# A change to a kernel

A Trainium2 kernel in raw Bass. Each change is traced through the code before it is run; then its result is given, and at the end why.

## The inputs

From the reference program:

~~~python
D_MODEL = 2048
BATCH = 1
SEQ = 256
DEPTH = 1
ATTN_HEADS = 16
ATTN_HEAD_DIM = 128
ATTN_W = ATTN_HEADS * ATTN_HEAD_DIM
SSM_HEADS = 32
SSM_HEAD_DIM = 64
SSM_W = SSM_HEADS * SSM_HEAD_DIM
MIX_W = ATTN_W + SSM_W
SSM_GROUPS = 8
SSM_HEADS_PER_GROUP = SSM_HEADS // SSM_GROUPS
SSM_STATE = 128
CONV_WIDTH = 5
CONV_DIM = SSM_W + 2 * SSM_GROUPS * SSM_STATE
CHUNK = 128
IN_W = 3 * ATTN_W + SSM_W + CONV_DIM + 2 * SSM_HEADS
DILATED_PATTERNS = ((128, 1), (512, 4), (2048, 16))
BLK = 64
NUM_BUCKETS = 32
MAX_DISTANCE = 1024
NEG_INF = -1e30
D_FF = 4 * D_MODEL
EPS = 1e-6
kernel_name = "hybrid_dilated_attn_ssd_block"
_drawn_inputs = setup_inputs
def setup_inputs(seed: int = 0) -> dict:
    key = jax.random.key(seed)
    ks = jax.random.split(key, 20)
    f32 = jnp.float32
    nrm = lambda k, shape, s: jax.random.normal(k, shape, f32) * s
    dt0 = jnp.exp(jax.random.uniform(ks[8], (DEPTH, 2, SSM_HEADS), f32,
                                     math.log(1e-3), math.log(1e-1)))
    return {
        "x": nrm(ks[0], (BATCH, SEQ, D_MODEL), 1.0),
        "norm_mix_g": 1.0 + nrm(ks[1], (DEPTH, D_MODEL), 0.02),
        "w_in": nrm(ks[2], (DEPTH, D_MODEL, IN_W), D_MODEL ** -0.5),
        "q_norm_g": 1.0 + nrm(ks[3], (DEPTH, ATTN_HEAD_DIM), 0.02),
        "k_norm_g": 1.0 + nrm(ks[4], (DEPTH, ATTN_HEAD_DIM), 0.02),
        "rel_bias": nrm(ks[5], (NUM_BUCKETS, ATTN_HEADS), 0.5),
        "conv_w": nrm(ks[6], (DEPTH, CONV_WIDTH, CONV_DIM), CONV_WIDTH ** -0.5),
        "conv_b": nrm(ks[7], (DEPTH, CONV_DIM), 0.01),
        "dt_bias": dt0 + jnp.log(-jnp.expm1(-dt0)),
        "a_log": jnp.log(jax.random.uniform(ks[9], (DEPTH, 2, SSM_HEADS), f32, 1.0, 16.0)),
        "d_skip": 1.0 + nrm(ks[10], (DEPTH, SSM_HEADS), 0.1),
        "ssd_norm_g": 1.0 + nrm(ks[11], (DEPTH, SSM_W), 0.02),
        "w_out": nrm(ks[12], (DEPTH, MIX_W, D_MODEL), MIX_W ** -0.5),
        "norm_mlp_g": 1.0 + nrm(ks[13], (DEPTH, D_MODEL), 0.02),
        "w_up": nrm(ks[14], (DEPTH, D_MODEL, D_FF), D_MODEL ** -0.5),
        "w_down": nrm(ks[15], (DEPTH, D_FF, D_MODEL), D_FF ** -0.5),
    }
def setup_inputs(seed=0):
    import zlib
    import numpy as np
    out = dict(_drawn_inputs(seed))
    spreads = {}
    factors = {'norm_mix_g': 2.921,
     'q_norm_g': 8.0,
     'k_norm_g': 8.0,
     'conv_b': 5.512,
     'ssd_norm_g': 4.533,
     'norm_mlp_g': 3.404}
    for name, (base, spread) in spreads.items():
        noise = np.random.default_rng([zlib.crc32(name.encode()), seed]).standard_normal(out[name].shape)
        drawn = base * np.exp(spread * noise) if base else spread * noise
        out[name] = __import__('jax').numpy.asarray(drawn.astype(out[name].dtype))
    for name, factor in factors.items():
        out[name] = (out[name] * factor).astype(out[name].dtype)
    return out
~~~

## The kernel

This version passes the check below. Parts that the changes do not touch are left out, as marked.

~~~python
import math
from contextlib import ExitStack
import numpy as np
import concourse.bass as bass
from concourse import mybir
P = 128
SEQ, D_MODEL = 256, 2048
HEADS, HEAD_DIM = 16, 128
SSM_HEADS, GROUPS = 32, 8
PER_GROUP = SSM_HEADS // GROUPS
BUCKETS = 32
EPS = 1e-6
PATTERNS = ((128, 1), (512, 4), (2048, 16))
TT = SEQ // P
# ... lines 15 to 18 left out
X_SPLIT = 1280
WIN = 3 * CH
# ... lines 21 to 28 stand in the diff
    nb = BUCKETS // 2
    max_exact = nb // 2
# ... lines 31 to 42 left out
def build(nc, x, norm_mix_g, w_in, q_norm_g, k_norm_g, rel_bias, conv_w, conv_b, dt_bias, a_log,
# ... lines 44 to 46 left out
    ds = bass.ds
# ... lines 48 to 56 left out
    decay_rows = nc.dram_tensor("decay_rows", [64, SEQ], f32).ap()
    with ctx:
# ... lines 59 to 61 left out
        top = [end - 4 * words]
        def place(name, shape, dt=f32, at=None):
            size = 4 * int(np.prod(shape[1:]))
            offset = top[0] if at is None else at
            if at is None:
                top[0] += (size + 31) // 32 * 32
                assert top[0] <= end, (name, top[0], end)
            return nc.alloc_sbuf_tensor_at(name, shape, dt, offset=offset)
# ... lines 70 to 73 left out
        cat_base = top[0]
# ... lines 75 to 78 left out
        raw_at = [top[0] + 4 * KC * UNIT * j for j in range(CH)]
        raw = [place(f"raw{j}", [P, KC, UNIT]) for j in range(CH)]
# ... lines 81 to 88 stand in the diff
        small = place("small", [P, 48])
        halfneg = place("halfneg", [P, 8])
# ... lines 91 to 96 stand in the diff
        rowsA = place("rowsA", [P, P], at=cat_base + 24576)
        rowsB = place("rowsB", [114, P], at=cat_base + 25088)
# ... lines 99 to 103 left out
        rs_diag = place("rs_diag", [P, TT, P], at=phase + 25600)
        xg = [place(f"xg{i}", [P, KC, SEQ], at=phase + 2048 * i) for i in range(2)]
        def at_of(cursor, size):
            offset = cursor[0]
            cursor[0] += size
            return offset
        lo1 = [cat_base + 32768]
        dt_raw = place("dt_raw", [P, KT, 64], at=at_of(lo1, 4096))
        dt_hi = place("dt_hi", [P, KT, 64], f32r, at=at_of(lo1, 4096))
        dt_lo = place("dt_lo", [P, KT, 64], f32r, at=at_of(lo1, 4096))
        lo2 = [cat_base + 32768]
        lo3 = [cat_base]
# ... lines 116 to 131 stand in the diff
        zs = place("zs", [P, 4, SEQ], at=at_of(hi1, 4096))
        conv_in = place("conv_in", [P, 2, 4, SEQ + 4], at=at_of(hi1, 8320))
        assert hi1[0] <= end, (hi1[0], end)
        conv = place("conv", [P, 4, SEQ], at=at_of(lo3, 4096))
        conv_t = place("conv_t", [P, 4, SEQ], at=at_of(lo3, 4096))
        xbc = place("xbc", [P, 4, SEQ], at=at_of(lo3, 4096))
# ... lines 138 to 163 left out
        psum = ctx.enter_context(nc.psum_tensor("psum", [P, 8, UNIT], f32))
        M0, M1 = psum[:, 6, :], psum[:, 7, :]
        def bank_pair(n):
            return psum[:, 2 * n:2 * n + 2, :]
        def tiles(n):
            return bank_pair(n).rearrange("p b (t s) -> p (b t) s", t=2)
        def sem(name):
            return ctx.enter_context(nc.semaphore(name))
        raw_in = [sem(f"raw_in{j}") for j in range(CH)]
        hi_ready, lo_dve, chunk_used = sem("hi_ready"), sem("lo_dve"), sem("chunk_used")
        x_in_s = [sem(f"x_in{t}") for t in range(TT)]
        table_in, ones_rounded, sq_high, sq_low = (sem(n) for n in ("table_in", "ones_rounded", "sq_high", "sq_low"))
        rows_in, relw_in, col_in, dtw_in, dskip_in = (sem(n) for n in (
            "rows_in", "relw_in", "col_in", "dtw_in", "dskip_in"))
        consts, pool_masks = sem("consts"), sem("pool_masks")
        x_sq, x_sq_dve, x_ms, x_rs, rs_diagonal, rs_spread, rs_row_in = (sem(n) for n in (
            "x_sq", "x_sq_dve", "x_ms", "x_rs", "rs_diagonal", "rs_spread", "rs_row_in"))
        params_t, params_ready, rel_done, rel_copied, rel_stored = (sem(n) for n in (
            "params_t", "params_ready", "rel_done", "rel_copied", "rel_stored"))
        xt_done, xg_ready, xh_ready, xl_ready = (sem(n) for n in ("xt_done", "xg_ready", "xh_ready", "xl_ready"))
# ... lines 184 to 198 stand in the diff
        bias_in = [sem(f"bias_in{i}") for i in range(2)]
        qk_transposed, qkT_ready, scores, logits, neg_max, probs, recip, p_normed = (sem(n) for n in (
            "qk_transposed", "qkT_ready", "scores", "logits", "neg_max", "probs", "recip", "p_normed"))
        qkT_high, pT_high = sem("qkT_high"), sem("pT_high")
        p_transposed, pT_ready, pv_done, att_hi, att_lo = (sem(n) for n in (
            "p_transposed", "pT_ready", "pv_done", "att_hi", "att_lo"))
        xres_in, added, squared_mid, mid_step = sem("xres_in"), sem("added"), sem("squared_mid"), sem("mid_step")
        relu_done, relu_squared, hid_hi_s, hid_lo_s, down_added, out_stored = (sem(n) for n in (
            "relu_done", "relu_squared", "hid_hi_s", "hid_lo_s", "down_added", "out_stored"))
        block = ctx.enter_context(nc.Block())
        def positive(count):
            return not isinstance(count, int) or count > 0
# ... lines 211 to 216 left out
        def _(sp):
# ... lines 218 to 228 left out
            def ssd_window(w, m):
                for s in range(WIN):
                    r, j = divmod(s, CH)
                    if r < 2:
# ... lines 233 to 235 left out
                        if m is None and s == 5:
                            sp.dma_start(dt_raw[:, :, :], w_in_v[:, :, COL_DT:COL_DT + 64]).then_inc(dtw_in, 16)
                            sp.dma_start(dtcol[:, 0:1], dt_bias[0].rearrange("d (h o) -> (d h) o", o=1)).then_inc(col_in, 16)
                            sp.dma_start(dtcol[:, 1:2], a_log[0].rearrange("d (h o) -> (d h) o", o=1)).then_inc(col_in, 16)
                            sp.dma_start(dskip_all[:, :], d_skip[0:1, :].broadcast_to([P, SSM_HEADS])).then_inc(dskip_in, 16)
# ... lines 241 to 243 left out
            def load_decay(g):
                src = decay_rows.rearrange("(d h) s -> d h s", d=2)[:, ds(PER_GROUP * g, PER_GROUP), :]
# ... lines 246 to 260 stand in the diff
                    sp.wait_ge(logits, 4 * g + h + 1)
                    sp.dma_start(bias_t[h % 2][:, :].rearrange("p (o j) -> p o j", o=1),
                                 rel_tiles[:, ds(4 * g + h, 1), :]).then_inc(bias_in[h % 2], 16)
            def att_window(a, m, g):
                for s in range(WIN):
                    r, j = divmod(s, CH)
                    load(12 + 3 * a + r, j, [in_cols(j, (COL_Q, COL_K, COL_V)[r] + UNIT * a)])
                    if m is not None:
                        decay_loads(s, None, m)
                    if g is not None:
                        load_bias(s, g)
# ... lines 272 to 314 left out
        def _(pool):
            pool.memset(ident[:, :], 1.0).then_inc(consts, 1)
            pool.memset(ones[:, :], 1.0).then_inc(consts, 1)
            pool.memset(halfneg[:, :], -0.5).then_inc(consts, 1)
            pool.memset(relw[:, :], 1.0).then_inc(consts, 1)
            pool.memset(one_row[:, :], 1.0).then_inc(consts, 1)
            pool.memset(prefix[:, :, 0:1], 0.0).then_inc(consts, 1)
            pool.memset(conv_in[:, :, :, 0:2], 0.0).then_inc(consts, 1)
            pool.memset(conv_in[:, :, :, SEQ + 2:SEQ + 4], 0.0).then_inc(consts, 1)
            pool.memset(dtcol[:, 3:4], 1.0).then_inc(consts, 1)
            pool.memset(mask[:, :, :], 1.0).then_inc(consts, 1)
            pool.wait_ge(consts, 10)
            pool.memset(dtcol[0:32, 3:4], -1.0).then_inc(consts, 1)
# ... lines 328 to 355 stand in the diff
            act.dma_start(relw[0:BUCKETS, :], rel_bias).then_inc(relw_in, 16)
            act.wait_ge(table_in, 1)
            act.wait_ge(x_in_s[0], 16)
            act.activation(squares_act[:, :], x_in[:, 0, :], ACT.Square, accum_out=small[:, 0:1]).then_inc(x_sq, 1)
            act.wait_ge(x_in_s[1], 16)
            act.wait_ge(x_sq, 1)
            act.activation(squares_act[:, X_SPLIT:], x_in[:, 1, X_SPLIT:], ACT.Square, accum_out=small[:, 44:45]).then_inc(x_sq, 1)
            def x_high(R):
                r = R % 8
                act.wait_ge(xg_ready, R + 1)
                act.activation(actT_hi[:, KC * r:KC * r + KC, :], xg[R % 2][:, :, :], ACT.Copy).then_inc(xh_ready, 1)
            def high(U, j):
                act.wait_ge(raw_in[j], 48 * (U + 1))
                act.activation(w_hi[j][:, :, :], raw[j][:, :, :], ACT.Copy).then_inc(hi_ready, 1)
            def high_ahead(U0, s):
                n, j = divmod(s + LEAD, CH)
                high(U0 + n, j)
# ... lines 373 to 419 stand in the diff
                    act.wait_ge(qk_ss, n)
                act.activation(sq_tmp[:, :, :], bank_pair(i), ACT.Square).then_inc(qk_sq, 1)
            def v_copy(a):
                act.wait_ge(chunk_used, WIN * (5 + a))
                act.wait_ge(att_lo, 4 * a + 1)
                act.activation(v_hi[:, :, :], bank_pair(2), ACT.Copy).then_inc(v_high, 1)
            def att_slot(s, g):
                for h in range(4):
                    H = 4 * g + h
# ... lines 429 to 433 left out
                    if s == 6 + 4 * h:
                        act.wait_ge(neg_max, H + 1)
                        for t in range(TT):
                            ins = act.activation(prob[h % 2][:, t, :], prob[h % 2][:, t, :], ACT.Exp,
                                                 bias=soft[:, h % 2, 1, t:t + 1], accum_out=soft[:, h % 2, 2, t:t + 1])
# ... lines 439 to 461 left out
            for s in range(CH - LEAD, WIN):
# ... lines 463 to 466 left out
                if s == 7:
                    act.wait_ge(dt_step, 2)
                    act.activation(dtv["e"][:, :], dtv["e"][:, :], ACT.Exp, scale=-1.0).then_inc(dt_act, 1)
                if s == 8:
                    act.wait_ge(rel_stored, 16)
# ... lines 472 to 504 stand in the diff
                        if s == 2:
                            v_copy(g)
                        att_slot(s, g)
                    if s == 10:
                        qk_square(2 * a, 0, a)
                    if s == 18:
                        qk_square(2 * a + 1, 1, a)
# ... lines 512 to 561 left out
        def _(dve):
            tt_, ts_, stt_ = dve.tensor_tensor, dve.tensor_scalar, dve.scalar_tensor_tensor
# ... lines 564 to 567 left out
            dve.tensor_tensor_reduce(out=squares_dve[:, 0:X_SPLIT], in0=x_in[:, 1, 0:X_SPLIT], in1=x_in[:, 1, 0:X_SPLIT],
                                     scale=1.0, scalar=0.0, op0=ALU.mult, op1=ALU.add,
# ... lines 570 to 603 left out
            def x_low(R):
                r = R % 8
                dve.wait_ge(xh_ready, R + 1)
                tt_(actT_lo[:, KC * r:KC * r + KC, :], xg[R % 2][:, :, :],
                    actT_hi[:, KC * r:KC * r + KC, :].bitcast(f32), ALU.subtract).then_inc(xl_ready, 1)
            def low(U, j):
                dve.wait_ge(hi_ready, CH * U + j + 1)
                tt_(w_lo[j][:, :, :], raw[j][:, :, :], w_hi[j][:, :, :].bitcast(f32), ALU.subtract).then_inc(lo_dve, 1)
# ... lines 612 to 660 stand in the diff
                    ins = stt_(gate_t[:, c, :], xbc[:, c, :], dskip[:, ds(2 * G + c, 1)],
                               M0[:, SEQ * c:SEQ * (c + 1)], ALU.mult, ALU.add)
                ins.then_inc(m0_free, 1)
                dve.wait_ge(m0_free, G + 2)
                dve.wait_ge(z_ready, m + 1)
# ... lines 666 to 681 stand in the diff
                dve.wait_ge(normed, G + 1)
                dve.wait_ge(ssd_hi, G + 1)
                for c in range(2):
                    k = ds(KT + 2 * G + c, 1)
                    ins = stt_(cat_lo[:, k, :], gate_n[:, c:c + 1, :], parB[:, ds(96 + 2 * G + c, 1)],
                               cat_hi[:, k, :].bitcast(f32), ALU.mult, ALU.subtract)
                ins.then_inc(ssd_lo, 1)
# ... lines 689 to 723 stand in the diff
                sq = sq_tmp[:, :, :].rearrange("p t (h e) -> p (t h) e", e=HEAD_DIM)
                dve.tensor_reduce(qk_s[:, 0, :], sq, axis=AX.X, op=ALU.add).then_inc(qk_ss, 1)
                dve.wait_ge(qk_ss, n + 1)
                ts_(qk_s[:, 1, :], qk_s[:, 0, :], 1.0 / HEAD_DIM, EPS, ALU.mult, ALU.add).then_inc(qk_ms, 1)
            def qk_norm(n, i, a):
                dve.wait_ge(qk_rs, n + 1)
                if positive(4 * a):
# ... lines 731 to 734 left out
            def att_slot(s, g):
# ... lines 736 to 738 left out
                for h in range(4):
                    H = 4 * g + h
# ... lines 741 to 826 left out
            def dt_sums():
# ... lines 828 to 830 left out
                F, B = slice(0, 32), slice(32, 64)
                for c in range(TT):
                    ts_(dt_rows[F, c, :], prefix[F, c, 1:P + 1], -1.0, None, ALU.mult)
                    ts_(dt_rows[B, c, :], prefix[B, c, 0:P], -1.0, None, ALU.mult)
                    dve.tensor_copy(dt_rows[:, 3 + c, :], soft_dt[:, P * c:P * (c + 1)])
                ts_(dt_rows[F, 2, :], prefix[F, 0, 1:P + 1], -1.0, prefix[F, 0, P:P + 1], ALU.mult, ALU.add)
# ... lines 837 to 842 stand in the diff
                if 6 <= s < 9:
                    dt_softplus(s - 5)
                if s == 9:
# ... lines 846 to 865 stand in the diff
                    if g is not None:
                        att_slot(s, g)
                    for i in range(2):
                        if s == 10 + 8 * i:
                            qk_sum(2 * a + i)
                        if s == 12 + 8 * i:
                            qk_norm(2 * a + i, i, a)
# ... lines 873 to 941 left out
        def _(pe):
            def mm(o, lhsT, rhs, first, last, **kw):
                return pe.matmul(o, lhsT, rhs, start=first, stop=last, **kw)
# ... lines 945 to 967 left out
            def rows_round(R):
                r = R % 8
                bank = (M0, M1)[R % 2]
                if positive(R - 1):
                    pe.wait_ge(xg_ready, R - 1)
                for kk in range(KC):
                    for t in range(TT):
                        k = KC * r + kk
                        src = (x_in[:, t, P * k:P * k + P] if R < 8 else
# ... lines 977 to 1015 stand in the diff
                    if s == h:
                        pe.wait_ge(qk_normed, 2 * g + 2)
                        if h == 0:
                            pe.wait_ge(m0_free, 9)
                            pe.wait_ge(logits, 4 * g + 2)
                        if h == 1:
                            pe.wait_ge(m1_free, 9)
                            pe.wait_ge(att_lo, 4 * g + 1)
                        if h > 1:
                            pe.wait_ge(qkT_ready, H - 1)
# ... lines 1026 to 1058 left out
            pe.wait_ge(pool_masks, 1)
            pe.wait_ge(consts, 11)
            pe.wait_ge(rows_in, 128)
            pe.transpose(M0[:, 0:P], rowsA[:, :], ident[:, :])
            pe.transpose(M0[:, P:P + 114], rowsB[:, :], ident[0:114, 0:114]).then_inc(params_t, 1)
            pe.wait_ge(params_ready, 2)
            for R in range(3):
                if R == 0:
                    pe.wait_ge(x_in_s[0], 16)
# ... lines 1068 to 1077 stand in the diff
                pe.wait_ge(dt_lo_ready, 1)
                for k in range(KT):
                    for n, (w, a) in enumerate(((dt_hi, actT_lo), (dt_lo, actT_hi), (dt_hi, actT_hi))):
                        ins = mm(M0[0:64, 0:SEQ], w[:, k, :], a[:, k, :], k == 0 and n == 0, k == KT - 1 and n == 2)
                ins.then_inc(dt_done, 1)
            for s in range(WIN):
# ... lines 1084 to 1089 left out
                if s == 5:
                    pe.wait_ge(relw_in, 32)
                    pe.wait_ge(xg_ready, 8)
                    mm(M1[0:HEADS, :], relw[:, :], reltab[:, :], True, True).then_inc(rel_done, 1)
                if s == 6:
                    dt_unit()
                if s == 13:
                    pe.wait_ge(rel_copied, 1)
                    pe.wait_ge(dt_step, DT_STEPS)
# ... lines 1099 to 1104 stand in the diff
                    if j == 0:
                        if r < 2:
                            pe.wait_ge(xbc_in, 2 * (w - 1) + r + 1)
# ... lines 1108 to 1111 left out
            def att_window(a, m, g):
                for s in range(WIN):
                    r, j = divmod(s, CH)
                    if j == 0:
                        if m is not None:
                            pe.wait_ge((xbc_in, xbc_in, z_ready)[r], (7, 8, 4)[r])
                        elif r < 2:
                            pe.wait_ge(qk_normed, 2 * (a - 1) + r + 1)
                        else:
# ... lines 1121 to 1127 stand in the diff
                ssd_window(w, w - 1)
            att_window(0, 3, None)
            with pe.Fori(1, 4) as a:
                att_window(a, None, a - 1)
# ... lines 1132 to 1200 left out
~~~

## The check

Each version is built for the chip and then run in the instruction-level simulator with its race detector on. The run must end, and the outputs must be finite and agree with the reference within bounds. A version can fail by a data race, a semaphore race, a deadlock, NaN or inf, wrong values, a read of memory that it has not written, or a refusal by the build. The simulator fills memory that was never written with NaN and refuses most reads of bytes that still belong to an earlier tile.

## Change 1, to the kernel above

~~~diff
--- before.py
+++ after.py
@@ -21,8 +21,10 @@
 LEAD = 5
 COL_Q, COL_K, COL_V, COL_Z, COL_X = 0, 2048, 4096, 6144, 8192
 COL_B, COL_C, COL_DT = 10240, 11264, 12288
-GROUP_SLOT = (0, 12)
-CONV_SLOTS = {0: (0, 1), 1: (2,), 6: (3,), 7: (4,)}
+GROUP_SLOT = (-4, 8, 20)
+DECAY_SLOTS = {6: 0, 7: 1, 8: 2, 11: 3}
+CONV_SLOTS = {3: ((1, 0, 2),), 4: ((1, 2, 4),), 5: ((2, 0, 2),), 6: ((2, 2, 4), (3, 0, 2)), 7: ((3, 2, 4), (4, 0, 2)),
+              9: ((4, 2, 4),)}
 DT_STEPS = 21
 ROW = 384
 def t5_bucket(rel):
@@ -81,8 +83,9 @@
         w_lo = [place(f"w_lo{j}", [P, KC, UNIT], f32r, at=raw_at[j]) for j in range(CH)]
         w_hi = [place(f"w_hi{j}", [P, KC, UNIT], f32r) for j in range(CH)]
         ident = place("ident", [P, P])
+        ones_at = top[0]
         ones = place("ones", [P, P])
-        ones_r = place("ones_r", [P, P], f32r)
+        ones_r = place("ones_r", [P, P], f32r, at=ones_at)
         parA = place("parA", [P, P])
         parB = place("parB", [P, 114])
         gqk = place("gqk", [P, 1])
@@ -91,6 +94,7 @@
         dskip = place("dskip", [P, 16])
         dskip_all = place("dskip_all", [P, SSM_HEADS])
         tokp = place("tokp", [P, 5, 64])
+        tokn = place("tokn", [P, 2, 64])
         phase = top[0]
         x_in = place("x_in", [P, TT, D_MODEL], at=cat_base)
         squares_act = place("squares_act", [P, D_MODEL], at=cat_base + 16384)
@@ -116,16 +120,16 @@
         gate_t = place("gate_t", [P, 2, SEQ], at=at_of(lo2, 2048))
         gate = place("gate", [P, 2, SEQ], at=at_of(lo2, 2048))
         gate_sq = place("gate_sq", [P, 2, SEQ], at=at_of(lo2, 2048))
-        xtok = place("xtok", [P, TT, SEQ], at=at_of(lo2, 2048))
-        mean_sq = place("mean_sq", [P, SEQ], at=at_of(lo2, 1024))
-        log_ms = place("log_ms", [P, SEQ], at=at_of(lo2, 1024))
+        xdt_f = place("xdt_f", [P, TT, SEQ], at=at_of(lo2, 2048))
+        norm_diag = place("norm_diag", [P, TT, P], at=at_of(lo2, 1024))
         rnorm = place("rnorm", [P, SEQ], at=at_of(lo2, 1024))
-        newton = place("newton", [P, SEQ], at=at_of(lo2, 1024))
         sq_hi = place("sq_hi", [P, 2, SEQ], f32r, at=cat_base + 32768)
-        sq_lo = place("sq_lo", [P, 2, SEQ], f32r, at=lo2[0] - 3072)
+        sq_lo = place("sq_lo", [P, 2, SEQ], f32r, at=at_of(lo2, 2048))
+        norm_ms, norm_root = small[:, 32:34], small[:, 34:36]
         gate_n = gate_t
         hi1 = [phase + 4096]
-        mask = place("mask", [P, 6, P], at=at_of(hi1, 3072))
+        xdt_b = place("xdt_b", [P, TT, SEQ], at=at_of(hi1, 2048))
+        mask = place("mask", [P, 5, P], at=at_of(hi1, 2560))
         cbm = place("cbm", [P, 6, P], at=at_of(hi1, 3072))
         mix = [place(f"mix{i}", [P, 6, P], at=at_of(hi1, 3072)) for i in range(PER_GROUP)]
         decay = place("decay", [P, 2, PER_GROUP, SEQ], at=at_of(hi1, 8192))
@@ -184,15 +188,16 @@
         dt_hi_ready, dt_lo_ready, dt_done, dt_act, dt_step, dt_tok, decay_stored = (sem(n) for n in (
             "dt_hi_ready", "dt_lo_ready", "dt_done", "dt_act", "dt_step", "dt_tok", "decay_stored"))
         m0_free, m1_free = sem("m0_free"), sem("m1_free")
-        xbc_in, conv_step, conv_tanh, xbc_ready = (sem(n) for n in (
-            "xbc_in", "conv_step", "conv_tanh", "xbc_ready"))
+        xbc_in, conv_first, conv_step, conv_tanh, xbc_ready = (sem(n) for n in (
+            "xbc_in", "conv_first", "conv_step", "conv_tanh", "xbc_ready"))
         decay_in = sem("decay_in")
-        args_ready, decays_ready, scaled, mix_ready, y_done = (sem(n) for n in (
-            "args_ready", "decays_ready", "scaled", "mix_ready", "y_done"))
+        args_ready, decays_ready, mix_ready, y_done = (sem(n) for n in (
+            "args_ready", "decays_ready", "mix_ready", "y_done"))
         x_transposed, xtok_ready, cb_done, cb_masked = (sem(n) for n in (
             "x_transposed", "xtok_ready", "cb_done", "cb_masked"))
-        gated, gate_squared, norm_summed, ln_ready, rn_ready, newton_step, normed, ssd_hi, ssd_lo = (sem(n) for n in (
-            "gated", "gate_squared", "norm_summed", "ln_ready", "rn_ready", "newton_step", "normed", "ssd_hi", "ssd_lo"))
+        gated, gate_squared, norm_summed, ms_ready, root_ready, diag_ready, norm_spread, rn_ready = (sem(n) for n in (
+            "gated", "gate_squared", "norm_summed", "ms_ready", "root_ready", "diag_ready", "norm_spread", "rn_ready"))
+        normed, ssd_hi, ssd_lo = sem("normed"), sem("ssd_hi"), sem("ssd_lo")
         z_tanh, z_ready = sem("z_tanh"), sem("z_ready")
         qk_sq, qk_ss, qk_ms, qk_rs, qk_normed, v_high, v_low = (sem(n) for n in (
             "qk_sq", "qk_ss", "qk_ms", "qk_rs", "qk_normed", "v_high", "v_low"))
@@ -246,15 +251,15 @@
                 for d in range(2):
                     sp.dma_start(decay[:, d], src[d:d + 1].broadcast_to([P, PER_GROUP, SEQ])).then_inc(decay_in, 16)
             def decay_loads(s, w, m):
-                if s == 13 and m is not None:
-                    sp.wait_ge(args_ready, 8 * m + 4)
+                if s == 2 and m is not None:
+                    sp.wait_ge(decays_ready, 8 * m + 4)
                     load_decay(2 * m + 1)
-                if s == 23 and w is not None:
-                    if positive(w):
-                        sp.wait_ge(args_ready, 8 * w)
-                    else:
-                        sp.wait_ge(decay_stored, 32)
+                if s == 14 and m is not None and w is not None:
+                    sp.wait_ge(decays_ready, 8 * w)
                     load_decay(2 * w)
+                if s == 20 and m is None:
+                    sp.wait_ge(decay_stored, 32)
+                    load_decay(0)
             def load_bias(s, g):
                 if s in (10, 14, 18, 22):
                     h = (s - 10) // 4
@@ -328,28 +333,34 @@
             pool.wait_ge(consts, 11)
             pool.affine_select(out=ident[:, :], in_=ident[:, :], compare_op=ALU.is_equal, fill=0.0, base=0,
                                pattern=[[-1, P]], channel_multiplier=1).then_inc(pool_masks, 1)
-            for i in (0, 2):
-                pool.affine_select(out=mask[:, i, :], in_=mask[:, i, :], compare_op=ALU.is_ge, fill=0.0, base=0,
-                                   pattern=[[1, P]], channel_multiplier=-1).then_inc(pool_masks, 1)
-            for i in (3, 5):
+            for i in (1, 4):
                 pool.affine_select(out=mask[:, i, :], in_=mask[:, i, :], compare_op=ALU.is_ge, fill=0.0, base=0,
                                    pattern=[[-1, P]], channel_multiplier=1).then_inc(pool_masks, 1)
+            pool.affine_select(out=mask[:, 2, :], in_=mask[:, 2, :], compare_op=ALU.is_ge, fill=0.0, base=0,
+                               pattern=[[1, P]], channel_multiplier=-1).then_inc(pool_masks, 1)
             pool.wait_ge(x_ms, 1)
             pool.tensor_tensor(small[:, 4:6], small[:, 2:4], halfneg[:, 0:2], ALU.pow).then_inc(x_rs, 1)
             def qk_root(n):
                 pool.wait_ge(qk_ms, n + 1)
                 pool.tensor_tensor(qk_s[:, 2, :], qk_s[:, 1, :], halfneg[:, :], ALU.pow).then_inc(qk_rs, 1)
-            def att_window(a):
+            def norm_root_of(G):
+                pool.wait_ge(ms_ready, G + 1)
+                pool.tensor_tensor(norm_root, norm_ms, halfneg[:, 0:2], ALU.pow).then_inc(root_ready, 1)
+            with pool.Fori(1, 4) as w:
+                norm_root_of(2 * (w - 1))
+                norm_root_of(2 * (w - 1) + 1)
+            for n in range(2):
+                norm_root_of(6 + n)
+                qk_root(n)
+            with pool.Fori(1, 4) as a:
                 qk_root(2 * a)
                 qk_root(2 * a + 1)
-            att_window(0)
-            with pool.Fori(1, 4) as a:
-                att_window(a)
         @block.scalar
         def _(act):
             act.dma_start(x_in[:, 1, :].rearrange("p (n c) -> p n c", c=UNIT), x_v[:, 1]).then_inc(x_in_s[1], 16)
             act.wait_ge(consts, 2)
             act.activation(squares_act[:, 0:1], ones[:, 0:1], ACT.Square).then_inc(table_in, 1)
+            act.wait_ge(table_in, 1)
             act.activation(ones_r[:, :], ones[:, :], ACT.Copy).then_inc(ones_rounded, 1)
             act.dma_start(reltab[:, :], bias_table).then_inc(relw_in, 16)
             act.wait_ge(consts, 4)
@@ -373,47 +384,67 @@
             def xbc_copy(G, i, w):
                 act.wait_ge(chunk_used, WIN * w + CH * (i + 1))
                 if not isinstance(G, int) or G > 1:
-                    act.wait_ge(conv_step, 20 * (G - 1))
+                    act.wait_ge(conv_step, 16 * (G - 1))
                 act.wait_ge(consts, 8)
                 act.activation(conv_in[:, i, :, 2:2 + SEQ], tiles(i), ACT.Copy).then_inc(xbc_in, 1)
             def z_tanh_of(m):
                 act.wait_ge(chunk_used, WIN * (m + 1))
                 act.wait_ge(gated, 2 * m + 1)
                 act.activation(zs[:, :, :], tiles(2), ACT.Tanh, scale=0.5).then_inc(z_tanh, 1)
-            def head_exp(H, h):
+            def decays(G, h):
+                H, w = 4 * G + h, mix[h]
+                act.wait_ge(decay_in, 32 * (G + 1))
+                act.wait_ge(y_done, H + 1)
+                f, b = ds(H, 1), ds(32 + H, 1)
+                for k, (d, l, src, col) in enumerate(((1, 1, 1, b), (0, 1, 1, f), (1, 0, 0, b), (0, 0, 0, f))):
+                    ins = act.activation(w[:, 1 + k, :], decay[:, d, h, P * l:P * l + P], ACT.Relu,
+                                         bias=tokn[:, src, col], scale=-1.0)
+                ins.then_inc(args_ready, 1)
+                act.activation(w[:, 0, :], decay[:, 1, h, 0:P], ACT.Exp, bias=tokp[:, 2, b])
+                act.activation(w[:, 5, :], decay[:, 0, h, P:2 * P], ACT.Exp, bias=tokp[:, 2, f])
                 act.wait_ge(args_ready, H + 1)
-                act.activation(mix[h][:, :, :], mix[h][:, :, :], ACT.Exp).then_inc(decays_ready, 1)
+                act.activation(w[:, 1:5, :], w[:, 1:5, :], ACT.Exp, scale=-1.0).then_inc(decays_ready, 1)
+            def conv_first_of(G, i):
+                act.wait_ge(xbc_in, G + 1)
+                act.wait_ge(params_ready, 8)
+                if positive(G):
+                    act.wait_ge(xbc_ready, G)
+                for c in range(4):
+                    tile = 2 * G + c if c < 2 else (16 + G if c == 2 else 24 + G)
+                    ins = act.activation(conv[:, c, :], conv_in[:, i, c, 0:SEQ], ACT.Identity,
+                                         scale=parA[:, ds(tile, 1)], bias=parB[:, ds(32 + tile, 1)])
+                ins.then_inc(conv_first, 1)
             def conv_tanh_of(G):
-                act.wait_ge(conv_step, 20 * (G + 1))
+                act.wait_ge(conv_step, 16 * (G + 1))
                 act.activation(conv_t[:, :, :], conv[:, :, :], ACT.Tanh).then_inc(conv_tanh, 1)
+            def next_group(G, i, k):
+                if k == 2:
+                    conv_first_of(G, i)
+                if k in DECAY_SLOTS:
+                    decays(G, DECAY_SLOTS[k])
+                if k == 10:
+                    conv_tanh_of(G)
             def ssd_slot(s, m, more=True):
                 for i, o in enumerate(GROUP_SLOT):
                     G, k = 2 * m + i, s - o
-                    if k in (0, 1):
-                        for h in (2 * k, 2 * k + 1):
-                            head_exp(4 * G + h, h)
-                    if k == 2:
-                        act.wait_ge(x_transposed, G + 1)
-                        act.activation(xtok[:, :, :], M0.rearrange("p (t s) -> p t s", t=2), ACT.Copy)\
-                            .then_inc(xtok_ready, 1)
-                    if k == 8:
+                    if not 0 <= k < 16 or (i == 2 and not more):
+                        continue
+                    if k == 9:
                         act.wait_ge(gated, G + 2)
                         act.activation(gate_sq[:, :, :], gate[:, :, :], ACT.Square).then_inc(gate_squared, 1)
                         act.wait_ge(gate_squared, G + 1)
                         act.activation(sq_hi[:, :, :], gate_sq[:, :, :], ACT.Copy).then_inc(sq_high, 1)
-                    if k == 8 and (i == 0 or more):
-                        conv_tanh_of(G + 1)
-                    if k == 10:
-                        act.wait_ge(m1_free, G + 2)
-                        act.activation(log_ms[:, :], mean_sq[:, :], ACT.Ln).then_inc(ln_ready, 1)
-                        act.wait_ge(ln_ready, G + 1)
-                        act.activation(rnorm[:, :], log_ms[:, :], ACT.Exp, scale=-0.5).then_inc(rn_ready, 1)
-                    if k == 11:
+                    if k == 12:
+                        act.wait_ge(norm_spread, G + 1)
+                        act.activation(rnorm[:, :], M1[:, 0:SEQ], ACT.Copy).then_inc(m1_free, 1)
+                    if k == 13:
                         act.wait_ge(normed, G + 1)
                         for c in range(2):
                             ins = act.activation(cat_hi[:, ds(KT + 2 * G + c, 1), :], gate_n[:, c:c + 1, :], ACT.Copy,
                                                  scale=parB[:, ds(96 + 2 * G + c, 1)])
                         ins.then_inc(ssd_hi, 1)
+                    if i == 0 or (i == 1 and more):
+                        next_group(G + 1, 1 - i, k)
             def qk_square(n, i, a):
                 act.wait_ge(chunk_used, WIN * (4 + a) + CH * (i + 1))
                 if positive(n):
@@ -472,33 +503,39 @@
                     act.dma_start(rel_tiles.rearrange("p h j -> h p j"),
                                   bass.AP(rel_rows.tensor, P - 1, [[512, HEADS], [-1, P], [1, ROW]]))\
                         .then_inc(rel_stored, 16)
-                if s == 12:
+                if s == 11:
                     act.wait_ge(dt_step, 20)
                     act.dma_start(decay_rows[0:32, :].rearrange("h (c s) -> h c s", c=TT),
                                   prefix[0:32, :, 1:P + 1]).then_inc(decay_stored, 16)
                     act.dma_start(decay_rows[32:64, :].rearrange("h (c s) -> h c s", c=TT),
                                   prefix[32:64, :, 0:P]).then_inc(decay_stored, 16)
+                if s == 9:
+                    xbc_copy(0, 0, 0)
+                if s == 17:
+                    xbc_copy(1, 1, 0)
                 if s == 10:
-                    xbc_copy(0, 0, 0)
+                    conv_first_of(0, 0)
                 if s == 18:
-                    xbc_copy(1, 1, 0)
-                if s == GROUP_SLOT[1] + 8:
                     conv_tanh_of(0)
+                if s == 17:
+                    act.wait_ge(m1_free, 1)
+                if 17 <= s < 21:
+                    decays(0, s - 17)
             def ssd_window(w, m):
                 for s in range(WIN):
                     high_ahead(3 * w, s)
-                    if s == 2:
+                    if s == 0:
                         z_tanh_of(m)
                     ssd_slot(s, m)
-                    if s == 10:
+                    if s == 9:
                         xbc_copy(2 * w, 0, w)
-                    if s == 18:
+                    if s == 17:
                         xbc_copy(2 * w + 1, 1, w)
             def att_window(a, m, g):
                 for s in range(WIN):
                     high_ahead(12 + 3 * a, s)
                     if m is not None:
-                        if s == 2:
+                        if s == 0:
                             z_tanh_of(m)
                         ssd_slot(s, m, False)
                     if g is not None:
@@ -612,49 +649,39 @@
             def low_ahead(U0, s):
                 n, j = divmod(s + LEAD, CH)
                 low(U0 + n, j)
-            def decay_args(G, h):
-                H, w, rows = 4 * G + h, mix[h], decay
-                dve.wait_ge(decay_in, 32 * (G + 1))
-                dve.wait_ge(y_done, H + 1)
-                f, b = ds(H, 1), ds(32 + H, 1)
-                for k, (d, l, src, col) in enumerate((
-                        (0, 0, 0, f), (0, 1, 2, f), (0, 1, 1, f), (1, 0, 0, b), (1, 0, 2, b), (1, 1, 1, b))):
-                    ins = ts_(w[:, k, :], rows[:, d, h, P * l:P * l + P], tokp[:, src, col], 0.0, ALU.add, ALU.min)
-                ins.then_inc(args_ready, 1)
+            def scale_x(G):
+                dve.wait_ge(x_transposed, G + 1)
+                for n, (xdt, H) in enumerate(((xdt_f, 4 * G), (xdt_b, 32 + 4 * G))):
+                    dt = tokp[:, 3:5, ds(H, PER_GROUP)].rearrange("p t (h o) -> p t h o", o=1)\
+                        .broadcast_to([P, TT, PER_GROUP, 64])
+                    ins = tt_(xdt[:, :, :].rearrange("p t (h e) -> p t h e", e=64),
+                              M0.rearrange("p (t h e) -> p t h e", t=TT, e=64), dt, ALU.mult)
+                ins.then_inc(xtok_ready, 1)
             def mix_head(G, h):
                 H, w = 4 * G + h, mix[h]
                 dve.wait_ge(decays_ready, H + 1)
                 dve.wait_ge(cb_masked, G + 1)
-                for k0, k1, src, col in ((0, 2, 3, H), (2, 3, 4, H), (3, 4, 3, 32 + H), (4, 6, 4, 32 + H)):
-                    ins = stt_(w[:, k0:k1, :], w[:, k0:k1, :], tokp[:, src, ds(col, 1)], cbm[:, k0:k1, :],
-                               ALU.mult, ALU.mult)
-                ins.then_inc(scaled, 1)
-                dve.wait_ge(scaled, H + 1)
-                tt_(w[:, 0:6:5, :], w[:, 0:3:2, :], w[:, 3:6:2, :], ALU.add).then_inc(mix_ready, 1)
-            def convolve(G, i, taps):
-                dve.wait_ge(xbc_in, G + 1)
-                if 0 in taps and positive(G):
-                    dve.wait_ge(xbc_ready, G)
-                for k in taps:
-                    for c in range(4):
+                tt_(w[:, :, :], w[:, :, :], cbm[:, :, :], ALU.mult).then_inc(mix_ready, 1)
+            def convolve(G, i, pieces):
+                dve.wait_ge(conv_first, G + 1)
+                for k, c0, c1 in pieces:
+                    for c in range(c0, c1):
                         tile = 2 * G + c if c < 2 else (16 + G if c == 2 else 24 + G)
                         wt = parA[:, ds(32 * k + tile, 1)] if k < 4 else parB[:, ds(tile, 1)]
-                        src = conv_in[:, i, c, k:k + SEQ]
-                        if k == 0:
-                            ts_(conv[:, c, :], src, wt, parB[:, ds(32 + tile, 1)], ALU.mult, ALU.add)\
-                                .then_inc(conv_step, 1)
-                        else:
-                            dve.wait_ge(conv_step, 20 * G + 4 * (k - 1) + c + 1)
-                            stt_(conv[:, c, :], src, wt, conv[:, c, :], ALU.mult, ALU.add).then_inc(conv_step, 1)
+                        if k > 1:
+                            dve.wait_ge(conv_step, 16 * G + 4 * (k - 2) + c + 1)
+                        stt_(conv[:, c, :], conv_in[:, i, c, k:k + SEQ], wt, conv[:, c, :], ALU.mult, ALU.add)\
+                            .then_inc(conv_step, 1)
             def silu(G):
                 dve.wait_ge(conv_tanh, G + 1)
                 stt_(xbc[:, :, :], conv_t[:, :, :], 1.0, conv[:, :, :], ALU.add, ALU.mult).then_inc(xbc_ready, 1)
             def mask_cb(G):
                 dve.wait_ge(cb_done, G + 1)
                 cb = M1.rearrange("p (t l) -> p t l", l=P)
-                for k0, k1, b in ((0, 2, 0), (2, 3, 3), (3, 4, 0), (4, 6, 2)):
-                    ins = tt_(cbm[:, k0:k1, :], cb[:, b:b + k1 - k0, :], mask[:, k0:k1, :], ALU.mult)
-                ins.then_inc(cb_masked, 1)
+                blocks = cbm[:, :, :].rearrange("p (a b) l -> p a b l", b=2)
+                tt_(blocks[:, 0:3:2], cb.rearrange("p (a b) l -> p a b l", b=2),
+                    mask[:, 0:4, :].rearrange("p (a b) l -> p a b l", b=2), ALU.mult)
+                tt_(cbm[:, 2:4, :], cb[:, 1:3, :], mask[:, 2:5:2, :], ALU.mult).then_inc(cb_masked, 1)
             def gate_group(G, i, m):
                 dve.wait_ge(y_done, 4 * G + 8)
                 for c in range(2):
@@ -666,16 +693,14 @@
                 tt_(gate[:, :, :], gate_t[:, :, :], zs[:, 2 * i:2 * i + 2, :], ALU.mult).then_inc(gated, 1)
             def group_mean(G):
                 dve.wait_ge(norm_summed, G + 1)
-                ts_(mean_sq[:, :], M1[:, 0:SEQ], 1.0 / (4 * 256), EPS, ALU.mult, ALU.add).then_inc(m1_free, 1)
+                ts_(norm_ms, M1[:, 0:2 * TT:2], 1.0 / (4 * 256), EPS, ALU.mult, ALU.add).then_inc(ms_ready, 1)
+            def group_diag(G):
+                dve.wait_ge(root_ready, G + 1)
+                for t in range(TT):
+                    ins = ts_(norm_diag[:, t, :], ident[:, :], norm_root[:, t:t + 1], None, ALU.mult)
+                ins.then_inc(diag_ready, 1)
             def group_norm(G):
-                dve.wait_ge(rn_ready, G + 1)
-                stt_(newton[:, :], rnorm[:, :], -0.5, rnorm[:, :], ALU.mult, ALU.mult).then_inc(newton_step, 1)
-                dve.wait_ge(newton_step, 3 * G + 1)
                 dve.wait_ge(m1_free, G + 2)
-                tt_(newton[:, :], newton[:, :], mean_sq[:, :], ALU.mult).then_inc(newton_step, 1)
-                dve.wait_ge(newton_step, 3 * G + 2)
-                stt_(rnorm[:, :], newton[:, :], 1.5, rnorm[:, :], ALU.add, ALU.mult).then_inc(newton_step, 1)
-                dve.wait_ge(newton_step, 3 * G + 3)
                 rb = rnorm[:, :].rearrange("p (o s) -> p o s", o=1).broadcast_to([P, 2, SEQ])
                 tt_(gate_n[:, :, :], gate[:, :, :], rb, ALU.mult).then_inc(normed, 1)
             def group_low(G):
@@ -689,35 +714,41 @@
             def z_silu(m):
                 dve.wait_ge(z_tanh, m + 1)
                 stt_(zs[:, :, :], zs[:, :, :], 1.0, tiles(2), ALU.add, ALU.mult).then_inc(z_ready, 1)
-            def next_group(G, k):
-                if k == 9:
+            def next_group(G, i, k):
+                if k in CONV_SLOTS:
+                    convolve(G, i, CONV_SLOTS[k])
+                if k == 11:
                     silu(G)
-                if 8 <= k < 12:
-                    decay_args(G, k - 8)
+            def ssd_first(s, m):
+                if s - GROUP_SLOT[0] == 11:
+                    group_mean(2 * m)
+                if s - GROUP_SLOT[1] == 11:
+                    group_mean(2 * m + 1)
             def ssd_slot(s, m, more=True):
                 for i, o in enumerate(GROUP_SLOT):
                     G, k = 2 * m + i, s - o
-                    if k == 2:
+                    if not 0 <= k < 16 or (i == 2 and not more):
+                        continue
+                    if k == 1:
                         mask_cb(G)
+                        scale_x(G)
                     if 2 <= k < 6:
                         mix_head(G, k - 2)
                     if k == 8:
                         gate_group(G, i, m)
-                    if k == 8:
+                    if k == 9:
                         dve.wait_ge(sq_high, G + 1)
                         tt_(sq_lo[:, :, :], gate_sq[:, :, :], sq_hi[:, :, :].bitcast(f32), ALU.subtract)\
                             .then_inc(sq_low, 1)
-                    if k == 9:
-                        group_mean(G)
-                    if k == 10:
+                    if k == 11:
+                        group_diag(G)
+                    if k == 12:
                         group_norm(G)
-                    if k == 11:
+                    if k == 14:
                         group_low(G)
-                    if k in CONV_SLOTS and (i == 0 or more):
-                        convolve(G + 1, 1 - i, CONV_SLOTS[k])
-                    if i == 0 or more:
-                        next_group(G + 1, k)
-                if s == 2:
+                    if i == 0 or (i == 1 and more):
+                        next_group(G + 1, 1 - i, k)
+                if s == 1:
                     z_silu(m)
             def qk_sum(n):
                 dve.wait_ge(qk_sq, n + 1)
@@ -837,6 +868,7 @@
                 then_step(ts_(dt_rows[B, 2, :], prefix[B, 1, 0:P], -1.0, prefix[B, 0, P:P + 1], ALU.mult, ALU.subtract))
             def dt_tokens():
                 dve.wait_ge(dt_tok, 1)
+                ts_(tokn[:, :, :].rearrange("p a h -> p (a h)"), M1[:, 0:128], -1.0, None, ALU.mult)
                 dve.tensor_copy(tokp[:, :, :].rearrange("p a h -> p (a h)"), M1[:, 0:320]).then_inc(m1_free, 1)
             for s in range(CH - LEAD, WIN):
                 low_ahead(0, s)
@@ -846,20 +878,24 @@
                     dt_sums()
                 if s == 14:
                     dt_tokens()
-                if s - GROUP_SLOT[1] in CONV_SLOTS:
-                    if s - GROUP_SLOT[1] == 0:
-                        dve.wait_ge(params_ready, 8)
-                    convolve(0, 0, CONV_SLOTS[s - GROUP_SLOT[1]])
-                next_group(0, s - GROUP_SLOT[1])
-            dve.wait_ge(pool_masks, 5)
-            dve.wait_ge(m1_free, 1)
-            dve.wait_ge(params_ready, 8)
+                next_group(0, 0, s - GROUP_SLOT[1])
+                if s == 21:
+                    dve.wait_ge(pool_masks, 4)
+                    dve.wait_ge(m1_free, 1)
+                    dve.wait_ge(params_ready, 8)
+                    mask_cb(0)
+                    scale_x(0)
+                if s > 21:
+                    mix_head(0, s - 22)
             def ssd_window(w, m):
                 for s in range(WIN):
+                    ssd_first(s, m)
                     low_ahead(3 * w, s)
                     ssd_slot(s, m)
             def att_window(a, m, g):
                 for s in range(WIN):
+                    if m is not None:
+                        ssd_first(s, m)
                     low_ahead(12 + 3 * a, s)
                     if m is not None:
                         ssd_slot(s, m, False)
@@ -977,39 +1013,50 @@
                                acc[:, k // 4, t, P * (k % 4):P * (k % 4) + P])
                         ins = pe.transpose(bank[:, SEQ * kk + P * t:SEQ * kk + P * t + P], src, ident[:, :])
                 ins.then_inc(xt_done, 1)
-            def ssd_slot(s, m):
+            def group_products(G):
+                pe.wait_ge(xbc_ready, G + 1)
+                pe.wait_ge(m0_free, G + 1)
+                for t in range(TT):
+                    for c in range(2):
+                        ins = pe.transpose(M0[:, SEQ * t + P * c:SEQ * t + P * c + P],
+                                           xbc[:, c, P * t:P * t + P], ident[:, :])
+                ins.then_inc(x_transposed, 1)
+                pe.wait_ge(m1_free, G + 1)
+                for t in range(TT):
+                    ins = mm(M1[:, SEQ * (1 - t):SEQ * (2 - t)], xbc[:, 2, P * t:P * t + P], xbc[:, 3, :], True, True)
+                ins.then_inc(cb_done, 1)
+            def ssd_slot(s, m, more=True):
                 for i, o in enumerate(GROUP_SLOT):
                     G, k = 2 * m + i, s - o
-                    if k == 1:
-                        pe.wait_ge(xbc_ready, G + 1)
-                        pe.wait_ge(m0_free, G + 1)
-                        for t in range(TT):
-                            for c in range(2):
-                                ins = pe.transpose(M0[:, SEQ * t + P * c:SEQ * t + P * c + P],
-                                                   xbc[:, c, P * t:P * t + P], ident[:, :])
-                        ins.then_inc(x_transposed, 1)
-                        pe.wait_ge(m1_free, G + 1)
-                        for t in range(TT):
-                            ins = mm(M1[:, SEQ * t:SEQ * (t + 1)], xbc[:, 2, P * t:P * t + P], xbc[:, 3, :], True, True)
-                        ins.then_inc(cb_done, 1)
+                    if i == 2 and not more:
+                        continue
+                    if k == 0:
+                        group_products(G)
                     if k in (5, 7):
                         pe.wait_ge(xtok_ready, G + 1)
                         pe.wait_ge(mix_ready, 4 * G + k - 3)
-                        for t in range(TT):
-                            for h in (k - 5, k - 4):
-                                ins = mm(M0[64 * (h % 2):64 * (h % 2) + 64, SEQ * (h // 2):SEQ * (h // 2 + 1)],
-                                         xtok[:, t, 64 * h:64 * h + 64], mix[h][:, 4 * t:4 * t + 2, :],
-                                         t == 0, t == TT - 1)
-                                if t == TT - 1:
-                                    ins.then_inc(y_done, 1)
-                    if k == 9:
+                        for h in (k - 5, k - 4):
+                            rows, ch = slice(64 * (h % 2), 64 * (h % 2) + 64), slice(64 * h, 64 * h + 64)
+                            c0 = SEQ * (h // 2)
+                            both, second, first = slice(c0, c0 + SEQ), slice(c0 + P, c0 + SEQ), slice(c0, c0 + P)
+                            mm(M0[rows, both], xdt_f[:, 0, ch], mix[h][:, 4:6, :], True, False)
+                            mm(M0[rows, both], xdt_b[:, 1, ch], mix[h][:, 0:2, :], False, False)
+                            mm(M0[rows, second], xdt_f[:, 1, ch], mix[h][:, 2, :], False, False)
+                            mm(M0[rows, first], xdt_b[:, 0, ch], mix[h][:, 3, :], False, True).then_inc(y_done, 1)
+                    if k == 10:
                         pe.wait_ge(sq_low, G + 1)
                         pe.wait_ge(ones_rounded, 1)
                         pe.wait_ge(cb_masked, G + 1)
-                        for c in range(2):
-                            mm(M1[:, 0:SEQ], ones_r[:, :], sq_lo[:, c, :], c == 0, False)
-                            ins = mm(M1[:, 0:SEQ], ones_r[:, :], sq_hi[:, c, :], False, c == 1)
+                        for t in range(TT):
+                            for n, (sq, c) in enumerate(((sq_lo, 0), (sq_lo, 1), (sq_hi, 0), (sq_hi, 1))):
+                                ins = mm(M1[:, 2 * t:2 * t + 2], sq[:, c, P * t:P * t + P], ones_r[:, 0:2], n == 0, n == 3)
                         ins.then_inc(norm_summed, 1)
+                    if k == 11:
+                        pe.wait_ge(diag_ready, G + 1)
+                        pe.wait_ge(ms_ready, G + 1)
+                        for t in range(TT):
+                            ins = mm(M1[:, P * t:P * (t + 1)], ones_r[:, :].bitcast(f32), norm_diag[:, t, :], True, True)
+                        ins.then_inc(norm_spread, 1)
             def att_slot(s, g):
                 for h in range(4):
                     H = 4 * g + h
@@ -1068,10 +1115,10 @@
                     pe.wait_ge(x_in_s[1], 16)
                 rows_round(R)
                 if R == 0:
-                    pe.wait_ge(consts, 2)
+                    pe.wait_ge(ones_rounded, 1)
                     pe.wait_ge(rs_diagonal, 2)
                     for t in range(TT):
-                        ins = mm(bank_pair(2)[:, 0, P * t:P * (t + 1)], ones[:, :], rs_diag[:, t, :], True, True)
+                        ins = mm(bank_pair(2)[:, 0, P * t:P * (t + 1)], ones_r[:, :].bitcast(f32), rs_diag[:, t, :], True, True)
                     ins.then_inc(rs_spread, 1)
             def dt_unit():
                 pe.wait_ge(xg_ready, 8)
@@ -1099,6 +1146,8 @@
                     for i in range(5):
                         ins = pe.transpose(M1[:, 64 * i:64 * i + 64], dt_rows[:, i, :], ident[0:64, 0:64])
                     ins.then_inc(dt_tok, 1)
+                if s == 20:
+                    group_products(0)
             def ssd_window(w, m):
                 for s in range(WIN):
                     r, j = divmod(s, CH)
@@ -1121,7 +1170,7 @@
                             pe.wait_ge(v_low, a)
                     chunk_by_tokens(12 + 3 * a + r, j, r, actT_hi, actT_lo, 0)
                     if m is not None:
-                        ssd_slot(s, m)
+                        ssd_slot(s, m, False)
                     if g is not None:
                         att_slot(s, g)
             with pe.Fori(1, 4) as w:
~~~

### Trace

1. Inventory, in the diff's order.
 - Constants: GROUP_SLOT becomes (-4, 8, 20), DECAY_SLOTS is new, CONV_SLOTS now starts at 3.
 - Layout: ones_r is placed over ones; tokn (512 B) is new; xdt_f, norm_diag and sq_lo sit in lo2; xdt_b and a 5-block mask sit in hi1; norm_ms and norm_root use small columns 32:36.
 - Semaphores: conv_first, ms_ready, root_ready, diag_ready and norm_spread are new; scaled, ln_ready and newton_step go.
 - SP: the decay loads move to s = 2, 14, 20.
 - Pool: masks 1, 4, 2 are selected; norm_root_of is added.
 - ACT: decays, conv_first_of, next_group, a new ssd_slot, and rnorm copied from M1.
 - DVE: scale_x, a 16-step convolve, mask_cb, group_diag, tokn, a new prologue.
 - PE: group_products, four matmuls per head in M0, norm sums and the spread in M1.

2. Space. lo2: 4 x 2048 + 1024 + 1024 + 2048 = 12288, the same total as before. hi1 from phase: 4096 + 2048 + 2560 + 3072 + 12288 + 8192 + 4096 + 8320 = 44672, which is 1536 more. phase itself is unmoved (-512 for ones_r, +512 for tokn). `assert hi1[0] <= end` guards it, and end is left out, so the total cannot be formed.

3. ones_r over ones: is it written while ones is still read? ACT's Square reads ones[:, 0:1] and increments table_in; `act.wait_ge(table_in, 1)` now precedes the Copy. The rs_spread matmul reads ones_r after `pe.wait_ge(ones_rounded, 1)`. The printed readers are ordered.

4. Masks. pool_masks reaches 1 + 2 + 1 = 4, and DVE waits for 4. PE puts t=1 in M1 columns 0:256 and t=0 in 256:512. cbm 0,1 take cb 0,1 with masks 0,1; cbm 4,5 take cb 2,3 with masks 2,3; cbm 2,3 take cb 1,2 with masks 2,4 (`2:5:2` lies inside five blocks). The shapes [P,2,2,128] agree. Each DVE op has a single PSUM tensor input, as the PSUM page of the Trainium skill requires.

5. Head products. First matmul: start=True on the head's 256 columns and 64 rows. The other three accumulate, with stop on the last. Head 2 shares head 0's quadrants, but its start comes after head 0's group is finished, so cleared bits lose nothing. y_done rises 4 per group. `act.wait_ge(y_done, H + 1)` in decays asks for the previous group's head h, given the initial 4 that gate_group's `4 * G + 8` implies.

6. M1 cycle. PE's sums wait for cb_masked; group_mean reads columns 0 and 2; the spread waits for ms_ready and diag_ready; ACT copies M1 and increments m1_free to G + 2; group_products(G + 1) waits for that value. After G = 7 it is 9, as att_slot asks. The f32r operands of the sums pair with each other, and the spread is f32 with f32. The uses of M1 are chained.

7. Decay loads. `decay_loads` at s = 2 waits for decays_ready 8m + 4, all heads of group 2m. Prologue: SP at s = 20 waits for decay_stored 32, which ACT issues at s = 11; ACT's decays(0, 0) at s = 17 waits for decay_in 32. At that point ACT has needed raw chunks up to 22; the loads of SP's pacing are partly left out, and the printed waits show no cycle.

8. The convolution: who increments conv_first, and for which groups? convolve(G, ...) begins with `dve.wait_ge(conv_first, G + 1)`. The only increment is `ins.then_inc(conv_first, 1)` in conv_first_of. It is called in two places: the ACT prologue, `if s == 10: conv_first_of(0, 0)`, and ACT's next_group under `if k == 2`. The name is new, so unchanged lines left out cannot hold another increment.

9. When does next_group run with k == 2? ssd_slot calls it under `if i == 0 or (i == 1 and more)`.
 - i = 0: k = s + 4, and s runs 0..23, so k is 4..15 after the range test. k = 2 would need s = -2. It never occurs.
 - i = 1: k = s - 8, so k = 2 at s = 10, calling conv_first_of(2m + 2, 0).
 - i = 2: k = s - 20 covers 0..3, including 2 at s = 22, but the condition excludes i = 2.
 Thus odd groups never get their first tap. xbc_copy(1, 1, 0) fills conv_in[1] at prologue s = 17, and no conv_first_of(1, 1) follows it.

10. DVE has the same hole: CONV_SLOTS[3] = ((1, 0, 2),) for an odd group would need i = 0, k = 3, s = -1. The prologue calls only `next_group(0, 0, s - GROUP_SLOT[1])`, group 0. So odd groups would also miss two steps of their 16, and the wait `conv_step, 16 * (G + 1)` would lack them.

11. By hand. Prologue: conv_first = 1 at ACT s = 10. DVE does group 0: k = 3..9 at s = 11..17 gives 2 + 2 + 2 + 4 + 4 + 2 = 16 steps, and ACT's tanh at s = 18 is met. Silu follows at s = 19, group_products(0) at PE s = 20, mask_cb and scale_x at DVE s = 21, mix heads 0 and 1 at 22 and 23. The prologue ends.
 Window w = 1, m = 0, DVE s = 0: i = 0, G = 0, k = 4. mix_head(0, 2) runs, then next_group(1, 1, 4) calls convolve(1, 1, ((1, 2, 4),)), which waits for conv_first >= 2. The value is 1.

12. Can ACT reach its next increment, group 2 at s = 10? ACT at s = 5 has i = 0, k = 9 and waits for `gated, G + 2` = 2. gated is 1 until DVE's gate_group(0, ...) at k = 8, s = 4, which lies behind the blocked wait on DVE's in-order queue. ACT therefore stops at s = 5 or earlier: decays(1, 3) would come only at k = 11, and head 3's mix at DVE s = 1 is not made either, so PE's k = 7 wait on mix_ready 4 stops PE. No engine can raise conv_first to 2. The wait cycle is closed on every schedule.

13. Remaining places. sq_hi over gate_t: ACT writes after gated, PE's reads end before norm_spread, and DVE's gate_n write waits for m1_free G + 2. Pool's order in the last SSD window, norm 6, qk 0, norm 7, qk 1, matches DVE slots 7, 10, 19, 18/20: qk_norm(1) at s = 20 comes after ms_ready 8 at s = 19. xdt_f over dt_hi is written only after x_transposed, which PE raises after dt_unit.

14. Weighing. The prologue shows no printed race and no illegal operand; the unseen space limit leaves a small risk of a build refusal. The stop at DVE window 1, s = 0, on conv_first >= 2 is certain and is met first. The forecast is a deadlock.

Verdict before the run: it deadlocks (chance of passing: 3 in 100).

### Result

The version deadlocked.

~~~text
DeadlockException: Deadlock detected!
simulate(): machine quiescent with 38 timeline(s) still parked — deadlock:
  Core 0: DVE waits for ACT, ACT waits for PE, PE waits for DVE.
  The program has branches, so an instruction said to be still to come may never run.
  Core 0: DVE is stuck at I-12006 (FusedRegOps, just before kernel.py:673): conv_first (Sem150)
~~~

## Trying a fix

Steps 8 to 11 found this fault: DVE is stuck on conv_first because groups 1, 3, 5 and 7 never receive slots 0 to 3. Both engines need those slots at i == 2, with buffer index 1, and the prologue must supply them for group 1.

~~~diff
--- before.py
+++ after.py
@@ -444,6 +444,6 @@
                                                  scale=parB[:, ds(96 + 2 * G + c, 1)])
                         ins.then_inc(ssd_hi, 1)
-                    if i == 0 or (i == 1 and more):
-                        next_group(G + 1, 1 - i, k)
+                    if i != 1 or more:
+                        next_group(G + 1, (1 - i) % 2, k)
             def qk_square(n, i, a):
                 act.wait_ge(chunk_used, WIN * (4 + a) + CH * (i + 1))
@@ -522,4 +522,6 @@
                 if 17 <= s < 21:
                     decays(0, s - 17)
+                if s == 22:
+                    conv_first_of(1, 1)
             def ssd_window(w, m):
                 for s in range(WIN):
@@ -747,6 +749,6 @@
                     if k == 14:
                         group_low(G)
-                    if i == 0 or (i == 1 and more):
-                        next_group(G + 1, 1 - i, k)
+                    if i != 1 or more:
+                        next_group(G + 1, (1 - i) % 2, k)
                 if s == 1:
                     z_silu(m)
@@ -880,4 +882,5 @@
                     dt_tokens()
                 next_group(0, 0, s - GROUP_SLOT[1])
+                next_group(1, 1, s - GROUP_SLOT[2])
                 if s == 21:
                     dve.wait_ge(pool_masks, 4)
~~~

Each odd group now gets its first tap on ACT at s = 22 and two DVE steps at s = 23, so its 16 steps are complete and conv_first reaches 8. The preceding silu at s = 19 protects conv, and the copy at s = 17 supplies conv_in[1]. Unseen placements and the first real run of the new windows remain the risk; the printed waits after this point look consistent, so a pass is likely. Chance of passing: 82 in 100.

The patched version passed the check.

The pass confirms that every conv_first wait is now met and that the later windows run to the end with correct values; the patched version was not run on a chip. It cures the fault: it issues the missing taps, with only the waits that `conv_first_of` and `convolve` already hold, and gives up no part of the change. The four hunks were tested only together. The printed `next_group` calls show no further place to mend.

## Why change 1 failed

A wait can end only if each increment that it counts is issued by code that does not depend on that wait. Before the change DVE computed tap 0 itself in `convolve`, and with GROUP_SLOT (0, 12) all its k values fell inside the window for both parities, so no group's first tap depended on a slot across the window edge.

A chip would hang too: by the code the next increment of conv_first, group 2's at s = 10, stands behind ACT's blocked wait, and the Trainium skill (PSUM page) makes the VectorE and ScalarE queues strict FIFO.

The trace in hindsight. Steps 8 and 9 decided it: the new semaphore's increments were enumerated and k was evaluated for each slot offset. Step 10's second gap, the missing k = 3 steps of odd groups, is real in the failing version and closed in the patched version.

Step 12's `s = 5 or earlier` holds; the code gives s = 4, at the y_done wait in `decays(1, 2)`, because mix_ready stays 3 and y_done stays 6.

Step 2's doubt about `end`, which rested on left-out lines, is settled, since the program was built. Steps 3 and 7 rested partly on left-out lines. The failing run stopped too early to test the orders of step 6 and, but for xdt_f over dt_hi, those of step 13; the patched version ran through them and passed.

To carry over. When a software pipeline is shifted to an offset that straddles two windows, tabulate k for every slot offset, with its guards, on each engine and in the prologue. Check that every group, odd and even, gets each increment its waits count.
